# A change to a kernel

A Trainium2 kernel in raw Bass. Each change is traced through the code before it is run; then its result is given, and at the end why.

## The inputs

From the reference program:

~~~python
D_MODEL = 1024
BATCH = 1
SEQ = 2048
DEPTH = 1
CHUNK = 64
N_MIXERS = 3
PLE_DIM = 256
D_FF = 4 * D_MODEL
NORM_EPS = 1e-6
SSM_GROUP = 16
SSM_GROUPS = D_MODEL // SSM_GROUP
SSM_STATE = 64
DT_MIN = 1e-3
DT_MAX = 1e-1
CONV_WIDTH = 3
FOX_HEAD_DIM = 64
FOX_HEADS = D_MODEL // FOX_HEAD_DIM
Q_BLOCK = 128
N_SSM_LAYERS = len(range(0, DEPTH, N_MIXERS))
N_CONV_LAYERS = len(range(1, DEPTH, N_MIXERS))
N_FOX_LAYERS = len(range(2, DEPTH, N_MIXERS))
D_MIX = D_MODEL
EPS = 1e-6
NEG = -1e30
ATT_HEAD_DIM = 64
D_ATT = D_MIX // 4
ATT_HEADS = D_ATT // ATT_HEAD_DIM
ATT_LEFT_CHUNKS = 8
ATT_BAND = (ATT_LEFT_CHUNKS + 1) * CHUNK
MAX_REL = 128
N_REL = 2 * MAX_REL + 1
D_ML = D_MIX // 2
ML_HEADS = 4
ML_HEAD_DIM = D_ML // ML_HEADS
ML_CONV = 4
D_CONV = D_MIX - D_ATT - D_ML
CONV_WIDTH_2 = 31
IN_SIZES = (D_ATT, D_ATT, D_ATT, D_ATT,
            D_ML, D_ML, D_ML, D_ML, D_ML,
            ML_HEADS, ML_HEADS,
            D_CONV, D_CONV, D_CONV)
def setup_inputs(seed=0):
    out = dict(first_inputs(seed))
    for name, value in second_inputs(seed + 1).items():
        if name != "x":
            out[name + "_2"] = value
    return out
def setup_inputs(seed=0):
    import zlib
    import numpy as np
    out = dict(_drawn_inputs(seed))
    spreads = {}
    factors = {'norm_ple': 2.747, 'ssm_lam_re': 8.0, 'ml_b_i_2': 5.173}
    for name, (base, spread) in spreads.items():
        noise = np.random.default_rng([zlib.crc32(name.encode()), seed]).standard_normal(out[name].shape)
        drawn = base * np.exp(spread * noise) if base else spread * noise
        out[name] = __import__('jax').numpy.asarray(drawn.astype(out[name].dtype))
    for name, factor in factors.items():
        out[name] = (out[name] * factor).astype(out[name].dtype)
    return out
~~~

## The kernel

This version passes the check below. Parts that the changes do not touch are left out, as marked.

~~~python
import math
from contextlib import ExitStack
import concourse.bass as bass
from concourse import mybir
ALU = mybir.AluOpType
ACT = mybir.ActivationFunctionType
AX = mybir.AxisListType
F32 = mybir.dt.float32
F32R = mybir.dt.float32r
P = 128
SEQ = 2048
D = 1024
# ... lines 13 to 19 left out
def tools(nc, ctx, line=LINE):
# ... lines 21 to 25 left out
    def sb(name, shape, dt=F32):
        short = -(-nc.sbuf_base // 32) * 32 % line
        if short:
            ctx.enter_context(nc.sbuf_tensor(name + "_pad", [P, (line - short) // 4], F32))
        return ctx.enter_context(nc.sbuf_tensor(name, shape, dt))
    def ps(name, shape):
        return ctx.enter_context(nc.psum_tensor(name, shape, F32))
    def sem(name):
        held.append(nc.alloc_semaphore(name))
        return held[-1]
    return sb, ps, sem
T = 16
NCH = SEQ // T
NP = 32
H = 16
S8 = 8
QP = 4
NQ = NP // QP
QS = 2
# ... lines 45 to 55 stand in the diff
    U, Win, ident = env["U"], env["Win"], env["ident"]
    aT, pw, cst, eps = env["aT"], env["pw"], env["cst"], env["eps"]
    prm = sb("s5_prm", [P, 3, NP])
# ... lines 59 to 74 stand in the diff
    eyeh = sb("s5_eyeh", [P, H])
    zero = sb("s5_zero", [P, (S8 - 1) * H])
    psp = ps("s5_psp", [P, 1536])
    pst = ps("s5_pst", [P, 2, NCH])
    psz = ps("s5_psz", [P, HALF, TB4 * H])
# ... lines 80 to 90 stand in the diff
    ab_ready = [sem("s5_ab_pool"), sem("s5_ab_dve")]
    turned = lambda q: QS * (TURN_ORDER.index(q) + 1)
    psw_full, win_ready = sem("s5_psw_full"), sem("s5_win_ready")
    st_z, st_zero, zero_set, pool_set = sem("s5_st_z"), sem("s5_st_zero"), sem("s5_zero_set"), sem("s5_pool_set")
    maker = lambda q: 0 if q in POOL_Q else 1
    with nc.Block() as block:
        @block.sync
        def _(sp):
            sp.dma_start(prm[:], d["s5_prm"]).then_inc(ld_prm, 16)
# ... lines 100 to 108 stand in the diff
            sp.wait_ge(zero_set, 1)
            for i in range(2):
                sp.dma_start(d["z"][:, i * 512:(i + 1) * 512, 0:(S8 - 1) * H].rearrange("o (a b) n -> (o a) b n", a=P),
                             zero[:, None, :].to_broadcast([P, 4, (S8 - 1) * H])).then_inc(st_zero, 16)
            for hf in range(2):
                sp.wait_ge(z_ready, hf + 1)
                rows = d["z"][0].rearrange("(j g h) n -> g h j n", g=2, h=H)
                for g in range(2):
                    for b in range(TB4):
                        at = (S8 - 1) * H + b * TB4 * H
                        sp.dma_start(rows[g, :, hf * HALF:(hf + 1) * HALF, at:at + TB4 * H],
                                     zs[g * 64 + b * H:g * 64 + (b + 1) * H]).then_inc(st_z, 16)
                sp.wait_ge(st_z, 16 * 2 * TB4 * (hf + 1))
            sp.wait_ge(st_zero, 32)
# ... lines 123 to 135 stand in the diff
            act.activation(w[:, 2], w[:, 1], ACT.Exp).then_inc(act_prm, 1)
            act.wait_ge(dve_prm, 2)
            act.activation(w[:, 8], w[:, 7], ACT.Sin).then_inc(act_prm, 1)
# ... lines 139 to 151 stand in the diff
            def taps(hf):
                act.wait_ge(z_mm, hf + 1)
                if hf:
# ... lines 155 to 176 stand in the diff
            n = [0]
            def then(ins):
                n[0] += 1
                ins.then_inc(chain, 1)
                dve.wait_ge(chain, n[0])
            dve.wait_ge(ld_prm, 64)
            dve.wait_ge(act_prm, 1)
            dve.tensor_tensor(w[:, 1], prm[:, 0], w[:, 0], ALU.mult).then_inc(dve_prm, 1)
# ... lines 185 to 191 left out
            dve.memset(pw[:, 0, :, 0:1], 1.0)
            dve.memset(pw[:, 1, :, 0:1], 0.0)
# ... lines 194 to 198 left out
            dve.reciprocal(w[:, 6], w[:, 5])
            dve.wait_ge(act_prm, 5)
            a1r, a1i = pw[:, 0, :, 1], pw[:, 1, :, 1]
            dve.tensor_tensor(a1r, w[:, 2], w[:, 10], ALU.mult).then_inc(chain, 1)
# ... lines 203 to 205 left out
            while m < T:
                lo = pw[:, :, :, 1:m + 1]
                by_r, by_i = tmp[:, 0:2, :, 0:m], tmp[:, 2:4, :, 0:m]
                dve.tensor_tensor(by_r, lo, pw[:, 0:1, :, m:m + 1].to_broadcast([P, 2, NP, m]), ALU.mult).then_inc(chain, 1)
                n[0] += 1
                then(dve.tensor_tensor(by_i, lo, pw[:, 1:2, :, m:m + 1].to_broadcast([P, 2, NP, m]), ALU.mult))
                hi = pw[:, :, :, m + 1:2 * m + 1]
                dve.tensor_tensor(hi[:, 0], by_r[:, 0], by_i[:, 1], ALU.subtract).then_inc(chain, 1)
# ... lines 214 to 221 stand in the diff
            then(dve.tensor_tensor(w[:, 11], w[:, 5], w[:, 6], ALU.mult))
            then(dve.tensor_tensor(w[:, 3], a1i, lr, ALU.mult))
            then(dve.tensor_tensor(w[:, 4], w[:, 0], li, ALU.mult))
            then(dve.tensor_tensor(w[:, 5], w[:, 3], w[:, 4], ALU.subtract))
            then(dve.tensor_tensor(w[:, 12], w[:, 5], w[:, 6], ALU.mult))
            cr = w[:, 11, :, None].to_broadcast([P, NP, H])
            ci = w[:, 12, :, None].to_broadcast([P, NP, H])
            for i, (v, c) in enumerate(((0, cr), (1, ci), (1, cr), (0, ci))):
                dve.tensor_tensor(tmp[:, i], bst[:, v], c, ALU.mult).then_inc(chain, 1)
                n[0] += 1
            dve.wait_ge(chain, n[0])
            dve.tensor_tensor(tmp[:, 0], tmp[:, 0], tmp[:, 1], ALU.subtract).then_inc(chain, 1)
            n[0] += 1
            then(dve.tensor_tensor(tmp[:, 2], tmp[:, 2], tmp[:, 3], ALU.add))
# ... lines 236 to 241 stand in the diff
                dve.tensor_tensor(t0, v_r, p_r, ALU.mult).then_inc(chain, 1)
                n[0] += 1
                then(dve.tensor_tensor(t1, v_i, p_i, ALU.mult))
                dve.tensor_tensor(re, t0, t1, ALU.subtract).then_inc(chain, 1)
                n[0] += 1
                dve.wait_ge(chain, n[0])
                dve.tensor_tensor(t0, v_r, p_i, ALU.mult).then_inc(chain, 1)
                n[0] += 1
                then(dve.tensor_tensor(t1, v_i, p_r, ALU.mult))
                if negative:
                    return dve.scalar_tensor_tensor(im, t0, -1.0, t1, ALU.mult, ALU.subtract)
                return dve.tensor_tensor(im, t0, t1, ALU.add)
            def factors(hf):
                js = slice(hf * HALF, (hf + 1) * HALF)
                if hf:
                    dve.wait_ge(z_mm, hf)
                dve.tensor_copy(ab4[:, :, :, 0], bb[:, :, js])
                dve.tensor_copy(ca4[:, 0, :, 0], cst[:, 0, js])
                dve.tensor_scalar(ca4[:, 1, :, 0], cst[:, 1, js], -1.0, None, ALU.mult)
                shape = [P, HALF, TB4 - 1, H]
                flat = tmp[:].rearrange("p a j h -> p (a j h)")
                size = HALF * (TB4 - 1) * H
                t0, t1 = (flat[:, i * size:(i + 1) * size].rearrange("p (j t h) -> p j t h", j=HALF, h=H) for i in range(2))
                then(product(ab4[:, 0, :, 1:], ab4[:, 1, :, 1:], [bb[:, r, js, None, :] for r in range(2)],
                             [pw_ps[:, r, js, TB4:3 * TB4 + 1:TB4, None] for r in range(2)], t0, t1, shape, False))
                product(ca4[:, 0, :, 1:], ca4[:, 1, :, 1:], [cst[:, r, js, None, :] for r in range(2)],
                        [pw_ps[:, r, js, 1:TB4, None] for r in range(2)], t0, t1, shape, True).then_inc(fac_made, 1)
                dve.wait_ge(fac_made, hf + 1)
            def inputs(i):
# ... lines 271 to 284 stand in the diff
                then(dve.tensor_tensor(w[:, 13], skip[:, 0], skip[:, 1], ALU.mult))
                then(dve.tensor_tensor(zz[:], eyeh[:, None, :].to_broadcast([P, NP, H]),
                                       w[:, 13, :, None].to_broadcast([P, NP, H]), ALU.mult))
            def taps(hf):
                dve.wait_ge(z_copied, hf + 1)
                for g in range(2):
                    rows = slice(g * 64, g * 64 + H)
                    step = dve.tensor_tensor(zs[rows, :, 0:H], psz[rows, :, 0:H], zz[rows, hf * HALF:(hf + 1) * HALF], ALU.add)
                step.then_inc(z_ready, 1)
            dve.wait_ge(pw_copied, 2)
# ... lines 295 to 327 stand in the diff
            for i in range(2):
# ... lines 329 to 361 stand in the diff
                    pe.wait_ge(z_ready, hf)
                for j in range(HALF):
                    for ri in range(2):
                        for g in range(2):
                            rows = slice(g * 64, (g + 1) * 64)
                            last = pe.matmul(psz[rows, j], ab4[rows, ri, j].rearrange("p b h -> p (b h)"),
                                             ca4[rows, ri, j].rearrange("p a h -> p (a h)"), start=(ri == 0), stop=(ri == 1))
                last.then_inc(z_mm, 1)
            def turn(q):
                e = maker(q)
                i = (POOL_Q, DVE_Q)[e].index(q)
                pe.wait_ge(ab_ready[e], i + 1)
                for jj in range(QS):
                    n = turned(q) - QS + jj
                    if n >= 2:
# ... lines 377 to 395 stand in the diff
        sp.dma_start(mt[s * H:(s + 1) * H],
                     d["z"][0].rearrange("(g h) n -> h g n", h=H)[:, q * 2 * QP:(q + 1) * 2 * QP, lo:lo + T * H]).then_inc(ld_m, 16)
def s5_feedout(dve, env, q, ca, cat, chain, n):
    pw, cst = env["pw"], env["cst"]
    js = slice(q * QP, (q + 1) * QP)
    shape = [P, QP, T, H]
    c_r, c_i = (cst[:, r, js, None, :].to_broadcast(shape) for r in range(2))
    p_r, p_i = (pw[:, r, js, 1:, None].to_broadcast(shape) for r in range(2))
    dve.tensor_tensor(cat[:, 0], c_r, p_r, ALU.mult).then_inc(chain, 1)
    dve.tensor_tensor(cat[:, 1], c_i, p_i, ALU.mult).then_inc(chain, 1)
# ... lines 406 to 408 left out
    dve.tensor_tensor(cat[:, 0], c_r, p_i, ALU.mult).then_inc(chain, 1)
    dve.tensor_tensor(cat[:, 1], c_i, p_r, ALU.mult).then_inc(chain, 1)
# ... lines 411 to 414 left out
def s5_states(nc, env, d, ctx):
    sb, ps, sem = tools(nc, ctx)
    U, Win, aT, xs = env["U"], env["Win"], env["aT"], env["xs"]
    SC, SU = 8, NCH // 8
    t1 = sb("s5_t1", [P, 2, NP, SU])
    t2 = sb("s5_t2", [P, 2, NP, SU])
    ap = sb("s5_ap", [P, 2, NP, SU])
    psx = [ps(f"s5_psx{i}", [P, 2, 2, NCH]) for i in range(4)]
    ld_first = sem("s5_ld_first")
    x_mm, x_copied, chain, pchain = sem("s5_x_mm"), sem("s5_x_copied"), sem("s5_scan"), sem("s5_pool_scan")
    feed, fed = sem("s5_feed"), sem("s5_fed")
    BY_DVE = 22
    ORDER = [*range(BY_DVE // 2, NP // 2), *range(BY_DVE // 2)]
    pss = ps("s5_pss", [P, 2048])
    raw = Win[:].rearrange("p j a b m -> p (j a b m)")
# ... lines 430 to 436 left out
    size = 2 * BY_DVE * SU
    t1_ps, ap_ps = (pss[:, i * size:(i + 1) * size].rearrange("p (r j u) -> p r j u", r=2, j=BY_DVE) for i in range(2))
    at_ps = pss[:, 2 * size:2 * size + 2 * BY_DVE].rearrange("p (r j) -> p r j", r=2)
    with nc.Block() as block:
        @block.sync
        def _(sp):
# ... lines 443 to 451 left out
            sp.wait_ge(ld_first, 16 * S8)
        @block.tensor
        def _(pe):
            for i, j2 in enumerate(ORDER):
                if i >= 4:
                    pe.wait_ge(x_copied, i - 3)
                for jj in range(2):
                    j = 2 * j2 + jj
                    for ri in range(2):
# ... lines 461 to 467 left out
            for n in range(2 * NB * KD):
                i, m = NP // 2 + n, n // 2 % KD
                pe.wait_ge(x_copied, i - 3)
                cols = slice(n // (2 * KD) * TB + n % 2 * (TB // 2), n // (2 * KD) * TB + (n % 2 + 1) * (TB // 2))
# ... lines 472 to 477 left out
        def _(act):
            for i, j2 in enumerate(ORDER):
                act.wait_ge(x_mm, i + 1)
                act.copy(xs[:, :, 2 * j2:2 * j2 + 2, 1:NCH + 1], psx[i % 4][:]).then_inc(x_copied, 1)
            for n in range(2 * NB * KD):
# ... lines 483 to 486 left out
                act.copy(prod[b][:, prod_col(n % 2)], psx[i % 4][:].rearrange("p a b c -> p (a b c)")).then_inc(x_copied, 1)
        def scan(eng, chain, js, copied, first, by_step, by_chunk, t1, ap_of):
            n, pairs = [0], js.stop - js.start
            def then(ins, wait=True):
                n[0] += 1
                ins.then_inc(chain, 1)
                if wait:
                    eng.wait_ge(chain, n[0])
# ... lines 495 to 502 left out
            while m < SU:
                shape = [P, 2, pairs, m]
# ... lines 505 to 511 left out
            shape = [P, 2, pairs, SC]
# ... lines 513 to 516 left out
            shape = [P, 2, pairs, SU]
# ... lines 518 to 522 left out
        def _(dve):
            def first(then):
                js = slice(0, BY_DVE)
# ... lines 526 to 532 left out
        def _(pool):
            js = slice(BY_DVE, NP)
            scan(pool, pchain, js, (NP - BY_DVE) // 2, lambda then: None, lambda r: aT[:, r:r + 1, js, None],
                 lambda r: ap[:, r:r + 1, js], t1[:, :, js], None)
def s5_outputs(nc, env, d, ctx):
    sb, ps, sem = tools(nc, ctx)
    U, AHL, xs, ident = env["U"], env["AHL"], env["xs"], env["ident"]
# ... lines 540 to 548 left out
    y_mm, gelu_done, y_turned, hi_done, lo_done = (sem("s5_" + x) for x in ("y_mm", "gelu_done", "y_turned", "hi_done", "lo_done"))
    st_y = [sem("s5_st_y0"), sem("s5_st_y1")]
    with nc.Block() as block:
# ... lines 552 to 568 left out
        def _(pe):
            def outputs(q):
                if q:
                    pe.wait_ge(ld_m[q % 2], 16 * S8 * ((q + 1) // 2))
# ... lines 573 to 590 left out
            def turn(q):
# ... lines 592 to 604 left out
        def _(act):
            for q in range(NQ + 1):
# ... lines 607 to 615 left out
                if q:
                    r = q - 1
                    for i in range(4):
                        act.wait_ge(y_turned, 4 * r + i + 1)
                        act.copy(by_step(AHL[:, 0, r])[:, 4 * i:4 * i + 4], psq[i][:, :, 0:NCH // 2]).then_inc(hi_done, 1)
        @block.vector
        def _(dve):
# ... lines 623 to 628 left out
            for q in range(NQ):
                if q + 2 < NQ:
                    feedout(q + 2)
                for i in range(4):
# ... lines 633 to 638 left out
                    dve.tensor_copy(by_step(later[:, q % 2])[:, steps], psq[i][:, :, NCH // 2:]).then_inc(lo_done, 1)
def constants(nc, env, ctx):
    sb, ps, sem = tools(nc, ctx)
    env["lasting"] = ctx
    ctx.enter_context(nc.sbuf_tensor("right_pad", [P, nc.sbuf_top % LINE // 4], F32, side="right"))
    env["ident"] = ident = sb("ident", [P, P])
    env["eps"] = eps = sb("eps", [P, 1])
    env["halfpi"] = halfpi = sb("halfpi", [P, 1])
    made = sem("consts_made")
    with nc.Block() as block:
        @block.gpsimd
        def _(pool):
            pool.memset(ident[:], 0.0).then_inc(made, 1)
# ... lines 652 to 654 left out
            pool.affine_select(out=ident[:], in_=ident[:], compare_op=ALU.not_equal, fill=1.0, base=0,
                               pattern=[[-1, P]], channel_multiplier=1)
def s5_stage(nc, env, d):
    with ExitStack() as stage:
        env["held"] = ExitStack()
        at = -(-nc.sbuf_base // 32) * 32
        env["held"].enter_context(nc.sbuf_tensor("to_1k", [P, -at % 1024 // 4], F32))
        env["U"] = env["held"].enter_context(nc.sbuf_tensor("s5_U", [P, 2, 2 * NP, NCH], F32))
# ... lines 663 to 667 left out
        env["aT"] = stage.enter_context(nc.sbuf_tensor("s5_aT", [P, 2, NP], F32))
        env["pw"] = stage.enter_context(nc.sbuf_tensor("s5_pw", [P, 2, NP, T + 1], F32))
        env["cst"] = stage.enter_context(nc.sbuf_tensor("s5_cst", [P, 2, NP, H], F32))
        with ExitStack() as win:
            env["Win"] = win.enter_context(nc.sbuf_tensor("s5_Win", [P, NP, 2, 2, P], F32, side="right"))
            with ExitStack() as ctx:
                s5_setup(nc, env, d, ctx)
            env["xs"] = stage.enter_context(nc.sbuf_tensor("s5_xs", [P, 2, NP, NCH + 1], F32))
# ... lines 676 to 701 left out
TM_COLS = [256, 512, 512, 512]
TM_JOBS = [4, 4, 4, 4]
GATES = 8
G_COLS = TM_COLS[0] + GATES
# ... lines 706 to 708 left out
N_OPS, WB = 14, 2 * P
# ... lines 710 to 723 left out
before = lambda j, by_act: sum(b == by_act for b in BY_ACT[:j])
# ... lines 725 to 749 left out
def dense(nc, env, d, ctx):
    ctx.callback(env["held"].close)
    sb, ps, sem = tools(nc, ctx, 32)
    ident, eps = env["ident"], env["eps"]
# ... lines 754 to 774 left out
    TV = [VS[:, TB + i * (TB + TB // 2):TB + (i + 1) * (TB + TB // 2)] for i in range(2)]
    V = [halves(TV[i][:, TB // 2:]) for i in range(2)]
# ... lines 777 to 781 left out
    CV = nc.alloc_sbuf_tensor_at("CV", [P, 2, TB], F32, offset=x_at + cu_n)
# ... lines 783 to 818 left out
    sq_done, acc_done, ln_done, r_done = sem("sq_done"), sem("acc_done"), sem("ln_done"), sem("r_done")
# ... lines 820 to 832 left out
    ld_x, ld_y, ld_p, ld_g = sem("ld_x"), sem("ld_y"), [sem("ld_p0"), sem("ld_p1")], sem("ld_gains")
# ... lines 834 to 849 left out
        sem(n) for n in ("c1_kept", "u2_kept", "p5_kept", "c11_done", "u3_done", "paired"))
    b12_read, y_raw, t_raw, t_hi, t_lo, t_lo2 = (
        sem(n) for n in ("b12_read", "y_raw", "t_raw", "t_hi", "t_lo", "t_lo2"))
    with nc.Block() as block:
        @block.sync
        def _(sp):
# ... lines 856 to 866 left out
            for tb in range(NB):
# ... lines 868 to 870 left out
                sp.dma_start(X[:], d["x_feat"][:, :, tok:tok + TB].rearrange("k p n -> p k n")).then_inc(ld_x, 16)
# ... lines 872 to 906 left out
        def _(act):
# ... lines 908 to 911 left out
            def hi(w2, s, dst):
                act.wait_ge(raw_loaded[s], 16 * w2 + 16)
                act.copy(dst, WR[s][:]).then_inc(hi_done, 1)
# ... lines 915 to 917 left out
            act.copy(gwh[:], gwr[:]).then_inc(gh_done, 1)
            for s in range(2):
                whi(0, s)
            for tb in range(NB):
# ... lines 922 to 925 left out
                def t_high(rows):
                    for k in rows:
                        act.wait_ge(t_raw, 4 * tb + (2 if k < KD // 2 else 4))
                        act.copy(T_H[:, k], YR[:, k]).then_inc(t_hi, 1)
                def sums_high(n, b):
                    act.wait_ge(wsum_done, 3 * n + 3)
                    act.wait_ge(q6_done, n)
                    act.copy(b["sums"][0][:, 0:2], b["raw"][:, 0:2]).then_inc(wsh_done, 1)
                def last_sum_high(n, b, w):
                    act.wait_ge(raw_free, tb * N_TILE + w + 3)
                    act.wait_ge(q3_done, n)
                    act.copy(b["sums"][0][:, 2], b["raw"][:, 2]).then_inc(wsh_done, 1)
# ... lines 938 to 940 left out
                def keep_first(n, b, slot):
                    act.wait_ge(q1_done, n + 1)
                    act.wait_ge(paired, max(2 * n - 1, 0))
                    act.copy(b["c1"], ps4[slot][:, 1]).then_inc(c1_kept, 1)
# ... lines 945 to 960 left out
                def squares(n, k, count, gain=None):
# ... lines 962 to 964 left out
                    scale = {} if gain is None else {"scale": gain}
# ... lines 966 to 1031 left out
                def group(fg, last):
# ... lines 1033 to 1044 left out
                    def square(f, n, v, dst):
                        act.wait_ge(relu_done, F_SQ * g + n)
                        act.activation(dst, v, ACT.Square).then_inc(v_done, 1)
# ... lines 1048 to 1139 left out
                flat = lambda v: v.rearrange("p a b -> p (a b)")
# ... lines 1141 to 1155 left out
                def take(j):
# ... lines 1157 to 1161 left out
                    elif BY_ACT[j]:
# ... lines 1163 to 1166 left out
                        for i, t in enumerate(tiles_of(g, n)):
                            step = act.activation(V[j % 2][:, i], src[:, i], fn, scale=rsT[:, t:t + 1])
# ... lines 1169 to 1237 left out
        def _(pool):
# ... lines 1239 to 1251 left out
            for tb in range(NB):
# ... lines 1253 to 1294 left out
                def group(fg):
# ... lines 1296 to 1300 left out
                    def weight_sums(q):
                        w, n = WR[q % 2], 16 * g + 4 * q
                        part = lambda i: slice(i * WB, (i + 1) * WB)
# ... lines 1304 to 1365 left out
        def _(dve):
# ... lines 1367 to 1381 left out
            for tb in range(NB):
# ... lines 1383 to 1494 left out
                def group(fg, last):
# ... lines 1496 to 1502 left out
                    def second_t2(i):
                        dve.wait_ge(fl_done, F_LO * g + (2 + i + 1))
                        dve.wait_ge(fh_done, F_HI * g + (5 if i else 3))
                        t1 = TV[i][:, 0:TB // 2]
# ... lines 1507 to 1630 left out
                def convolve(j, i):
# ... lines 1632 to 1639 left out
                    for k in range(M_TAPS):
                        xk = halves(x[:, k:k + TB])
                        dve.wait_ge(mc, m0 + (k + 1))
                        if k == 0:
                            first = m_b[:, i:i + 1, None].to_broadcast([P, 2, HB])
                            step = dve.scalar_tensor_tensor(out[:], xk, m_w[:, i, 0:1], first, ALU.mult, ALU.add)
                        else:
                            step = dve.scalar_tensor_tensor(out[:], xk, m_w[:, i, k:k + 1], out[:], ALU.mult, ALU.add)
                        step.then_inc(conv_out if k == M_TAPS - 1 else mc, 1)
                    dve.tensor_copy(mx_tail[:, i], x[:, tail]).then_inc(mc, 1)
                def add_tap(n):
                    k, t = n // 2, n % 2
                    xk = CU[:, t, k:k + TB]
                    if k == 0:
                        dve.wait_ge(cu_done, CU_INC * tb + 3 * t + 3)
                        step = dve.tensor_scalar(CV[:, t], xk, c_w[:, t, 0:1], c_b[:, t:t + 1], ALU.mult, ALU.add)
                    else:
                        dve.wait_ge(tap, N_TAP * tb + (n - 1))
                        step = dve.scalar_tensor_tensor(CV[:, t], xk, c_w[:, t, k:k + 1], CV[:, t], ALU.mult, ALU.add)
                    step.then_inc(tap, 1)
                taps = 0
                for j in range(N_COPY):
# ... lines 1662 to 1681 left out
                    elif KINDS[j] == "tm":
# ... lines 1683 to 1687 left out
                        flat = lambda v: v[:].rearrange("p a b -> p (a b)")
                        for i, t in enumerate(tiles_of(g, n)):
                            part = slice(i * TM_COLS[g], (i + 1) * TM_COLS[g])
                            step = dve.tensor_scalar(flat(V[j % 2])[:, part], src[:, i, 0:TM_COLS[g]], rsT[:, t:t + 1], None, ALU.mult)
                        if g == 0:
                            ts = slice(2 * n, 2 * n + 2)
                            step = dve.tensor_tensor(gT[:, ts], src[:, :, TM_COLS[0]:G_COLS],
# ... lines 1695 to 1720 left out
        def _(pe):
            def product(out, k_tiles, passes, wait=None):
                for k in range(k_tiles):
                    if wait:
                        wait(k)
                    for i, (l, r) in enumerate(passes(k)):
                        last = pe.matmul(out, l, r, start=(k == 0 and i == 0), stop=(k == k_tiles - 1 and i == 2))
                return last
# ... lines 1729 to 2041 left out
A_HEADS, A_DIM = 4, 64
# ... lines 2043 to 2062 left out
def attention(nc, env, d, ctx):
    sb, ps, sem = tools(nc, ctx)
    ident, eps, rows = env["ident"], env["eps"], env["rows"]
    env["weights"] = ExitStack()
    env["weights"].enter_context(nc.sbuf_tensor("o_w_pad", [P, nc.sbuf_top % 1024 // 4], F32, side="right"))
    env["wh"] = wh = nc.alloc_sbuf_tensor_at("o_wh", [P, KD, D], F32R, offset=nc.sbuf_top)
    env["wl"] = wl = env["weights"].enter_context(nc.sbuf_tensor("o_wl", [P, KD, D], F32R, side="right"))
# ... lines 2070 to 2072 left out
    qk, v, z, bias, gain, blk, sq, rr = (entry.qk, entry.v, entry.z, entry.bias, entry.gain, entry.blk, entry.sq, entry.rr)
# ... lines 2074 to 2094 left out
    sq_done, ms_done, r_done, qk_done = entry.sq_done, entry.ms_done, entry.r_done, entry.qk_done
# ... lines 2096 to 2195 left out
            def copy(u, g):
                act.wait_ge(t_done, 2 * u + g + 1)
                if u >= 2:
                    act.wait_ge(pv_done, u - 1)
                nb = n_keys(u)
                act.copy(pT[:, u % 2, g, 0:nb], t_ps[:, 0:nb * QB].rearrange("p (t n) -> p t n", n=QB)).then_inc(p_done, 1)
            def inverse(i):
                act.wait_ge(var, i + 1)
                if i:
                    act.wait_ge(y_norm, i)
                act.activation(cvr[:], spare[:], ACT.Ln, bias=eps[:]).then_inc(spare_free, 1)
                act.wait_ge(spare_free, spare_var(i) + 1)
                act.activation(cvr[:], cvr[:], ACT.Exp, scale=-0.5).then_inc(cvr_done, 1)
# ... lines 2209 to 2340 left out
M_HEADS = 4
MC = 128
# ... lines 2343 to 2346 left out
LG = 2
# ... lines 2348 to 2353 left out
        _, _, sem = tools(nc, ctx)
        self.at = self.end = at
        self.nc, self.d, self.n = nc, d, M_HEADS * N_MC
        self.A, self.B, self.C, self.E, self.T, self.one = (self.place(f"m_row_{n}", [self.n, MC]) for n in "ABCETO")
# ... lines 2358 to 2363 left out
        self.ld, self.a_done, self.v_done, self.st, self.turned, self.tok_done = (
            sem(f"m_{n}") for n in ("ld_gates", "a_done", "v_done", "st_rows", "turned", "tok_done"))
    def place(self, name, shape):
        self.end, at = self.end + -(-math.prod(shape[1:]) * 4 // LINE) * LINE, self.end
        return self.nc.alloc_sbuf_tensor_at(name, shape, F32, offset=at)
    def load(self, sp):
        H = M_HEADS
# ... lines 2371 to 2402 left out
        A, B, C, E, T, mp = (v[:] for v in (self.A, self.B, self.C, self.E, self.T, self.mp))
        flat = lambda i: self.ends[:, i].rearrange("p h c -> p (h c)")
        def then(ins):
            n[0] += 1
            ins.then_inc(v_done, 1)
            dve.wait_ge(v_done, n[0])
# ... lines 2409 to 2435 left out
        turned = lambda i: tokens_at[:, i * self.n:(i + 1) * self.n].rearrange("p (h c) -> p h c", h=M_HEADS)
# ... lines 2437 to 2457 left out
        _, _, sem = tools(nc, ctx)
# ... lines 2459 to 2463 left out
        self.bias = put("at_bias", [P, A_HEADS, WIN], low + v_n + z_n)
        self.low_end = low + v_n + z_n + bias_n
        self.sq = put("at_sq", [P, 2, QC], at)
        self.blk = put("at_blk", [P, P], at + 2 * QC * 4)
# ... lines 2468 to 2474 left out
        self.g_done, self.blk_set, self.sq_done, self.ms_done, self.ln_done, self.r_done, self.qk_done = (
            sem(f"at_{n}") for n in ("g_done", "blk_set", "sq_done", "ms_done", "ln_done", "r_done", "qk_done"))
# ... lines 2477 to 2483 left out
        at = slice(c * QC, (c + 1) * QC)
# ... lines 2485 to 2497 left out
    def square(self, pool, i):
        if i % 4 == 0:
            pool.wait_ge(self.ld_qk[i // 4], 16)
        if i >= 2:
            pool.wait_ge(self.ms_done, i - 1)
        pool.tensor_tensor(self.sq[:, i % 2], self.rows_of(i), self.rows_of(i), ALU.mult).then_inc(self.sq_done, 1)
# ... lines 2504 to 2508 left out
    def inverse(self, act, i, src, eps):
        act.wait_ge(self.ms_done, i + 1)
        if i >= 2:
            act.wait_ge(self.qk_done, i - 1)
        act.activation(self.rr[:, i % 2], src, ACT.Ln, bias=eps[:]).then_inc(self.ln_done, 1)
        act.wait_ge(self.ln_done, i + 1)
        act.activation(self.rr[:, i % 2], self.rr[:, i % 2], ACT.Exp, scale=-0.5).then_inc(self.r_done, 1)
    def scale(self, dve, i):
        gain = self.gain[:, i % 4 // A_TILES:i % 4 // A_TILES + 1]
        dve.wait_ge(self.r_done, i + 1)
        dve.scalar_tensor_tensor(self.rows_of(i), self.rows_of(i), gain, self.rr[:, i % 2], ALU.mult, ALU.mult).then_inc(self.qk_done, 1)
def mlstm_chunks(nc, env, d, ctx):
    for name, shape in (("o_m", [P, 2, KD, OT]), ("o_z", [P, 2, C_TILES, OT]), ("o_x", [P, 2, KD, OT])):
# ... lines 2522 to 2525 left out
    sb, ps, sem = tools(nc, ctx)
    ident, eps, rows = env["ident"], env["eps"], env["rows"]
    H, R = M_HEADS, rows.n
# ... lines 2529 to 2554 left out
    ssq, ln, rr = (sb(f"m_{n}", [P, 2, H]) for n in ("ssq", "ln", "rr"))
# ... lines 2556 to 2561 left out
    flat = lambda v: v.rearrange("p h n -> p (h n)")
# ... lines 2563 to 2566 left out
    cols = lambda c: slice(c % LG * MC, (c % LG + 1) * MC)
    landed = lambda c: 16 * (c // (2 * LG) + 1)
    names = ("e w wcp qp dm s kt sd kw num upd c neg den rec h hm sq rn r h2 h3 x om").split()
    S = {n: sem(f"m_{n}_done") for n in names}
    (e_done, w_done, wcp_done, qp_done, dm_done, s_done, kt_done, sd_done, kw_done, num_done, upd_done, c_done,
     neg_done, den_done, rec_done, h_done, hm_done, sq_done, rn_done, r_done, h2_done, h3_done, x_done, om_done) = S.values()
# ... lines 2573 to 2753 left out
            def spread(c, i, stop):
                return pe.matmul(flat(e_ps[:]), of_chunk[:, c:c + 1].to_broadcast([P, P]), flat(row_parts[i][:]), start=True, stop=stop)
# ... lines 2756 to 2802 left out
    sb, ps, sem = tools(nc, ctx, 1024)
    ident, wh, wl = env["ident"], env["wh"], env["wl"]
# ... lines 2805 to 2809 left out
    ld_m, ld_x, st = env["ld_m"], env["ld_x"], [sem(f"o_st{s}") for s in range(2)]
    cv_done, gated, mh_done, ml_done, y_done, add_done, turned, xs_copied = (
        sem(f"o_{n}") for n in ("cv_done", "gated", "mh_done", "ml_done", "y_done", "add_done", "turned", "xs_copied"))
# ... lines 2813 to 2913 left out
def tiles(w, cols, k_tiles=None):
# ... lines 2915 to 2970 left out
    for name, shape in shapes.items():
# ... lines 2972 to 3003 left out
~~~

## The check

Each version is built for the chip and then run in the instruction-level simulator with its race detector on. The run must end, and the outputs must be finite and agree with the reference within bounds. A version can fail by a data race, a semaphore race, a deadlock, NaN or inf, wrong values, a read of memory that it has not written, or a refusal by the build. The simulator fills memory that was never written with NaN and refuses most reads of bytes that still belong to an earlier tile.

## Change 1, to the kernel above

~~~diff
--- before.py
+++ after.py
@@ -45,11 +45,14 @@
 NS = NP // QS
 TB4 = 4
 HALF = NP // 2
-POOL_Q = list(range(10))
-DVE_Q = list(range(10, NS))
-FEED = [("square", 12, 20), ("turn", 0), ("square", 20, 24), ("turn", 1), ("turn", 10), ("square", 24, 28), ("turn", 11), ("turn", 2),
-        ("square", 28, 32), ("taps", 0), ("turn", 12), ("turn", 3), ("turn", 13), ("turn", 4), ("turn", 5), ("turn", 6), ("turn", 7),
-        ("taps", 1), ("turn", 14), ("turn", 8), ("turn", 15), ("turn", 9)]
+POOL_Q = list(range(13))
+DVE_Q = list(range(13, NS))
+X_PIECE, X_SLOTS, X_FROM, POWERS_FROM = 2, 4, 10, 28
+N_X = T // X_PIECE
+X_EARLY = 3
+FEED = [("square", 3), ("square", 4), ("turn", 0), ("square", 5), ("turn", 1), ("square", 6), ("turn", 2), ("square", 7), ("inverse",),
+        ("taps", 0), ("turn", 13), ("turn", 3), ("spread",), ("turn", 4), ("turn", 5), ("turn", 6), ("turn", 14), ("taps", 1),
+        ("turn", 7), ("turn", 8), ("turn", 9), ("turn", 15), ("turn", 10), ("turn", 11), ("turn", 12)]
 TURN_ORDER = [step[1] for step in FEED if step[0] == "turn"]
 def s5_setup(nc, env, d, ctx):
     sb, ps, sem = tools(nc, ctx)
@@ -59,16 +62,15 @@
     bst = sb("s5_bst", [P, 2, NP, H])
     gain = sb("s5_gain", [P, NP, H])
     skip = sb("s5_skip", [P, 2, NP])
-    sq = sb("s5_sq", [P, 2, 4 * NCH])
-    blk = sb("s5_blk", [P, P])
-    rms = sb("s5_rms", [P, 2, NCH])
+    ssq, rms, inv = (sb(f"s5_{n}", [P, T]) for n in ("ssq", "rms", "inv"))
+    inv_rows = sb("s5_inv_rows", [P, T, H])
     w = sb("s5_w", [P, 14, NP])
-    pwr = sb("s5_pwr", [P, 2, NP, T])
+    pwr = sb("s5_pwr", [P, 3, NP, T])
     bb = sb("s5_bb", [P, 2, NP, H])
+    bsum = sb("s5_bsum", [P, NP, H])
     ab4 = sb("s5_ab4", [P, 2, HALF, TB4, H])
     ca4 = sb("s5_ca4", [P, 2, HALF, TB4, H])
-    ab = [[sb(f"s5_ab{i}{k}", [P, 2, QS, T, H]) for k in range(2)] for i in range(2)]
-    abt = sb("s5_abt", [P, 2, QS, T, H])
+    ab = [[sb(f"s5_ab{i}{k}", [P, 3, QS, T, H]) for k in range(n)] for i, n in enumerate((2, 1))]
     tmp = sb("s5_tmp", [P, 4, NP, H])
     zs = sb("s5_zs", [P, HALF, TB4 * H])
     zz = gain
@@ -80,11 +82,16 @@
     psw = [ps(f"s5_psw{i}", [P, 4, P]) for i in range(2)]
     pw_ps = psp[:, 0:2 * NP * (T + 1)].rearrange("p (r j t) -> p r j t", r=2, j=NP)
     n_by_dve = len(DVE_Q) * QS
-    pwr_ps = psp[:, 2 * NP * (T + 1):2 * NP * (T + 1) + 2 * n_by_dve * T].rearrange("p (r j t) -> p r j t", r=2, t=T)
+    pwr_ps = psp[:, 2 * NP * (T + 1):2 * NP * (T + 1) + 3 * n_by_dve * T].rearrange("p (r j t) -> p r j t", r=3, t=T)
+    of_win = lambda at, n: Win[:, at:at + n].rearrange("p j a b m -> p (j a b m)")
+    ring = of_win(X_FROM, 4 * X_SLOTS).rearrange("p (i t n) -> p i t n", i=X_SLOTS, t=X_PIECE)
+    in_ring = lambda q: X_FROM - QS < q * QS < X_FROM + 4 * X_SLOTS
+    powers = of_win(POWERS_FROM, 3).rearrange("p (r j t) -> p r j t", r=3, t=T)
     first_by_dve = DVE_Q[0] * QS
-    ld_prm, ld_skip, ld_u = sem("s5_ld_prm"), sem("s5_ld_skip"), [sem(f"s5_ld_u{i}") for i in range(8)]
+    ld_prm, ld_skip, ld_u = sem("s5_ld_prm"), sem("s5_ld_skip"), [sem("s5_ld_u0"), sem("s5_ld_u1")]
+    ld_x = [sem(f"s5_ld_x{i}") for i in range(N_X)]
     act_prm, sq_done, rms_sqrt = sem("s5_act_prm"), sem("s5_sq_done"), sem("s5_rms_sqrt")
-    ss_mm, r_made, blk_set = sem("s5_ss_mm"), sem("s5_r_made"), sem("s5_blk_set")
+    r_made, spread_done = sem("s5_r_made"), sem("s5_spread_done")
     dve_prm, chain, pchain = sem("s5_dve_prm"), sem("s5_chain"), sem("s5_pchain")
     pw_made, pw_copied, bb_made = sem("s5_pw_made"), sem("s5_pw_copied"), sem("s5_bb_made")
     fac_made, z_mm, z_copied, z_ready = sem("s5_fac_made"), sem("s5_z_mm"), sem("s5_z_copied"), sem("s5_z_ready")
@@ -100,9 +107,20 @@
             sp.dma_start(bst[:], d["s5_bc"][:, 0:2]).then_inc(ld_prm, 16)
             sp.dma_start(cst[:], d["s5_bc"][:, 2:4]).then_inc(ld_prm, 16)
             sp.dma_start(gain[:], d["s5_gain"]).then_inc(ld_prm, 16)
-            for i in range(8):
+            def load_x(i):
+                if i >= X_SLOTS:
+                    sp.wait_ge(sq_done, X_PIECE * (i - X_SLOTS + 1))
+                sp.dma_start(ring[:, i % X_SLOTS], d["x_chunk"][:, i * X_PIECE:(i + 1) * X_PIECE]).then_inc(ld_x[i], 16)
+            def load_u(i):
                 hf, gs = i // 4, slice(i % 4 * 16, (i % 4 + 1) * 16)
-                sp.dma_start(U[:, hf, gs], d["x_group"][:, hf, gs]).then_inc(ld_u[i], 16)
+                sp.dma_start(U[:, hf, gs], d["x_group"][:, hf, gs]).then_inc(ld_u[hf], 16)
+            for i in range(N_X - 1):
+                load_x(i)
+            for i in range(2):
+                load_u(i)
+            load_x(N_X - 1)
+            for i in range(2, 8):
+                load_u(i)
             sp.wait_ge(pool_set, 1)
             for g in range(2):
                 sp.dma_start(skip[g * 64:g * 64 + H], d["s5_skip"][g * H:(g + 1) * H]).then_inc(ld_skip, 16)
@@ -123,13 +141,11 @@
         @block.scalar
         def _(act):
             def square(i):
-                piece, part = i // 4, i % 4
-                act.wait_ge(ld_u[piece], 16)
-                if i >= 2:
-                    act.wait_ge(ss_mm, i - 1)
-                gs = piece % 4 * 16 + part * 4
-                act.activation(sq[:, i % 2].rearrange("p (g c) -> p g c", c=NCH), U[:, piece // 4, gs:gs + 4],
-                               ACT.Square).then_inc(sq_done, 1)
+                act.wait_ge(ld_x[i], 16)
+                for n in range(X_PIECE):
+                    t = i * X_PIECE + n
+                    v = ring[:, i % X_SLOTS, n]
+                    act.activation(v, v, ACT.Square, accum_out=ssq[:, t:t + 1]).then_inc(sq_done, 1)
             act.wait_ge(ld_prm, 64)
             act.activation(w[:, 0], prm[:, 2], ACT.Exp).then_inc(act_prm, 1)
             act.wait_ge(dve_prm, 1)
@@ -139,13 +155,13 @@
             act.activation(w[:, 9], w[:, 7], ACT.Abs).then_inc(act_prm, 1)
             act.wait_ge(act_prm, 4)
             act.activation(w[:, 10], w[:, 9], ACT.Sin, scale=-1.0, bias=env["halfpi"][:]).then_inc(act_prm, 1)
-            for i in range(12):
+            for i in range(X_EARLY):
                 square(i)
             act.wait_ge(pw_made, 1)
+            for s in range(T):
+                act.copy(pwr[:, :, :, s], powers[:, :, :, T - 1 - s]).then_inc(pw_copied, 1)
             for r in range(2):
                 act.copy(pw_ps[:, r], pw[:, r]).then_inc(pw_copied, 1)
-            for s in range(T):
-                act.copy(pwr[:, :, :, s], pw[:, :, :, T - 1 - s]).then_inc(pw_copied, 1)
             act.copy(aT[:], pw[:, :, :, T])
             act.wait_ge(pw_copied, 2 + T)
             act.copy(pwr_ps[:], pwr[:, :, first_by_dve:]).then_inc(pw_copied, 1)
@@ -155,22 +171,23 @@
                     act.wait_ge(st_z, 16 * 2 * TB4 * hf)
                 act.copy(zs[:], psz[:]).then_inc(z_copied, 1)
             def turn(q):
+                if in_ring(q):
+                    act.wait_ge(sq_done, T)
                 for jj in range(QS):
                     n = turned(q) - QS + jj
                     act.wait_ge(psw_full, n + 1)
                     act.copy(Win[:, q * QS + jj].rearrange("p a b m -> p (a b) m"), psw[n % 2][:]).then_inc(win_ready, 1)
             def inverse():
-                act.wait_ge(ss_mm, 32)
-                act.activation(rms[:], pst[:], ACT.Sqrt, scale=1.0 / D, bias=eps[:]).then_inc(rms_sqrt, 1)
+                act.wait_ge(sq_done, T)
+                act.activation(rms[:], ssq[:], ACT.Sqrt, scale=1.0 / D, bias=eps[:]).then_inc(rms_sqrt, 1)
             for step, *at in FEED:
                 if step == "square":
-                    for i in range(*at):
-                        square(i)
-                    if at[1] == 32:
-                        inverse()
+                    square(*at)
+                elif step == "inverse":
+                    inverse()
                 elif step == "turn":
                     turn(*at)
-                else:
+                elif step == "taps":
                     taps(*at)
         @block.vector
         def _(dve):
@@ -214,8 +231,11 @@
                 n[0] += 1
                 then(dve.tensor_tensor(hi[:, 1], by_r[:, 1], by_i[:, 0], ALU.add))
                 m *= 2
-            dve.tensor_scalar(w[:, 0], a1r, -1.0, None, ALU.add).then_inc(pw_made, 1)
-            dve.wait_ge(pw_made, 1)
+            then(dve.tensor_scalar(w[:, 0], a1r, -1.0, None, ALU.add))
+            first_r, first_i = pw[:, 0, :, 0:T], pw[:, 1, :, 0:T]
+            dve.tensor_copy(powers[:, 0], first_r)
+            dve.tensor_tensor(powers[:, 1], first_i, first_r, ALU.subtract)
+            dve.scalar_tensor_tensor(powers[:, 2], first_i, -1.0, first_r, ALU.mult, ALU.subtract).then_inc(pw_made, 1)
             then(dve.tensor_tensor(w[:, 3], w[:, 0], lr, ALU.mult))
             then(dve.tensor_tensor(w[:, 4], a1i, li, ALU.mult))
             then(dve.tensor_tensor(w[:, 5], w[:, 3], w[:, 4], ALU.add))
@@ -236,6 +256,7 @@
             dve.tensor_tensor(bb[:, 0], tmp[:, 0], gain[:], ALU.mult).then_inc(bb_made, 1)
             dve.tensor_tensor(bb[:, 1], tmp[:, 2], gain[:], ALU.mult).then_inc(bb_made, 1)
             dve.wait_ge(bb_made, 2)
+            dve.tensor_tensor(bsum[:], bb[:, 0], bb[:, 1], ALU.add).then_inc(bb_made, 1)
             def product(re, im, v, p, t0, t1, shape, negative):
                 v_r, v_i = (v[r].to_broadcast(shape) for r in range(2))
                 p_r, p_i = (p[r].to_broadcast(shape) for r in range(2))
@@ -271,14 +292,15 @@
                 q = DVE_Q[i]
                 js = slice(q * QS, (q + 1) * QS)
                 at = slice(i * QS, (i + 1) * QS)
-                flat = tmp[:].rearrange("p a j h -> p (a j h)")
-                size = QS * T * H
-                t0, t1 = (flat[:, k * size:(k + 1) * size].rearrange("p (j t h) -> p j t h", j=QS, h=H) for k in range(2))
-                if i >= 2:
-                    dve.wait_ge(psw_full, turned(DVE_Q[i - 2]))
-                product(ab[1][i % 2][:, 0], ab[1][i % 2][:, 1], [bb[:, r, js, None, :] for r in range(2)],
-                        [pwr_ps[:, r, at, :, None] for r in range(2)], t0, t1, [P, QS, T, H], False).then_inc(ab_ready[1], 1)
-                dve.wait_ge(ab_ready[1], i + 1)
+                shape = [P, QS, T, H]
+                if i == 0:
+                    dve.wait_ge(bb_made, 3)
+                else:
+                    dve.wait_ge(psw_full, turned(DVE_Q[i - 1]))
+                for k, b in enumerate((bsum[:], bb[:, 0], bb[:, 1])):
+                    step = dve.tensor_tensor(ab[1][0][:, k], b[:, js, None, :].to_broadcast(shape),
+                                             pwr_ps[:, k, at, :, None].to_broadcast(shape), ALU.mult)
+                step.then_inc(ab_ready[1], 1)
             def skips():
                 dve.wait_ge(pool_set, 4)
                 dve.wait_ge(ld_skip, 32)
@@ -295,33 +317,24 @@
             factors(0)
             skips()
             dve.wait_ge(pw_copied, 3 + T)
-            for i in range(4):
-                inputs(i)
+            inputs(0)
             dve.wait_ge(rms_sqrt, 1)
-            dve.reciprocal(pst[:], rms[:]).then_inc(r_made, 1)
-            dve.wait_ge(r_made, 1)
-            for hf in range(2):
+            then(dve.reciprocal(inv[:], rms[:]))
+            dve.tensor_copy(inv_rows[:], inv[:, :, None].to_broadcast([P, T, H])).then_inc(r_made, 1)
+            factors(1)
+            taps(0)
+            inputs(1)
+            def scale(hf):
+                dve.wait_ge(spread_done, 1)
+                dve.wait_ge(ld_u[hf], 64)
                 then(dve.tensor_tensor(U[:, hf], U[:, hf], pst[:, hf, None, :].to_broadcast([P, 2 * NP, NCH]), ALU.mult))
-                if hf == 0:
-                    taps(0)
-                    factors(1)
-            for i in range(4, len(DVE_Q)):
-                inputs(i)
+            scale(0)
             taps(1)
+            inputs(2)
+            scale(1)
         @block.gpsimd
         def _(pool):
-            n = [0]
-            def then(ins):
-                n[0] += 1
-                ins.then_inc(pchain, 1)
-                pool.wait_ge(pchain, n[0])
             pool.memset(skip[:], 0.0).then_inc(pool_set, 1)
-            then(pool.memset(blk[:], 1.0))
-            cols = blk[:].rearrange("p (s h) -> p s h", h=H)
-            then(pool.affine_select(out=cols, in_=cols, compare_op=ALU.is_ge, fill=0.0, base=0,
-                                    pattern=[[-H, P // H], [0, H]], channel_multiplier=1))
-            pool.affine_select(out=cols, in_=cols, compare_op=ALU.is_ge, fill=0.0, base=H - 1,
-                               pattern=[[H, P // H], [0, H]], channel_multiplier=-1).then_inc(blk_set, 1)
             pool.memset(zero[:], 0.0).then_inc(zero_set, 1)
             pool.memset(eyeh[:], 0.0).then_inc(pool_set, 1)
             pool.wait_ge(pool_set, 2)
@@ -329,33 +342,24 @@
                 pool.affine_select(out=eyeh[:], in_=eyeh[:], compare_op=ALU.not_equal, fill=1.0, base=-64 * i,
                                    pattern=[[-1, H]], channel_multiplier=1).then_inc(pool_set, 1)
                 pool.wait_ge(pool_set, 3 + i)
-            pool.wait_ge(bb_made, 2)
-            pool.wait_ge(pw_copied, 2 + T)
+            pool.wait_ge(bb_made, 3)
+            pool.wait_ge(pw_copied, T)
             for i, q in enumerate(POOL_Q):
                 js = slice(q * QS, (q + 1) * QS)
                 shape = [P, QS, T, H]
-                b_r, b_i = (bb[:, r, js, None, :].to_broadcast(shape) for r in range(2))
-                p_r, p_i = (pwr[:, r, js, :, None].to_broadcast(shape) for r in range(2))
-                pool.tensor_tensor(abt[:, 0], b_r, p_r, ALU.mult).then_inc(pchain, 1)
-                n[0] += 1
-                then(pool.tensor_tensor(abt[:, 1], b_i, p_i, ALU.mult))
                 if i >= 2:
                     pool.wait_ge(psw_full, turned(POOL_Q[i - 2]))
-                then(pool.tensor_tensor(ab[0][i % 2][:, 0], abt[:, 0], abt[:, 1], ALU.subtract))
-                pool.tensor_tensor(abt[:, 0], b_r, p_i, ALU.mult).then_inc(pchain, 1)
-                n[0] += 1
-                then(pool.tensor_tensor(abt[:, 1], b_i, p_r, ALU.mult))
-                pool.tensor_tensor(ab[0][i % 2][:, 1], abt[:, 0], abt[:, 1], ALU.add).then_inc(ab_ready[0], 1)
-                pool.wait_ge(ab_ready[0], i + 1)
+                for k, b in enumerate((bsum[:], bb[:, 0], bb[:, 1])):
+                    step = pool.tensor_tensor(ab[0][i % 2][:, k], b[:, js, None, :].to_broadcast(shape),
+                                              pwr[:, k, js, :, None].to_broadcast(shape), ALU.mult)
+                step.then_inc(ab_ready[0], 1)
         @block.tensor
         def _(pe):
-            pe.wait_ge(blk_set, 1)
-            def square(i):
-                pe.wait_ge(sq_done, i + 1)
-                for g in range(4):
-                    last = pe.matmul(pst[:, i // 16], blk[:], sq[:, i % 2, g * NCH:(g + 1) * NCH],
-                                     start=(i % 16 == 0 and g == 0), stop=(i % 16 == 15 and g == 3))
-                last.then_inc(ss_mm, 1)
+            def spread():
+                pe.wait_ge(r_made, 1)
+                for hf in range(2):
+                    last = pe.matmul(pst[:, hf], inv_rows[:, hf * S8:(hf + 1) * S8].rearrange("p s h -> p (s h)"), ident[:], start=True, stop=True)
+                last.then_inc(spread_done, 1)
             def taps(hf):
                 pe.wait_ge(fac_made, hf + 1)
                 if hf:
@@ -377,19 +381,17 @@
                         pe.wait_ge(win_ready, n - 1)
                     for hf in range(2):
                         for ri in range(2):
-                            last = pe.transpose(psw[n % 2][:, 2 * hf + ri],
-                                                ab[e][i % 2][:, ri, jj, hf * S8:(hf + 1) * S8].rearrange("p s h -> p (s h)"), ident[:])
+                            for k in (0, 2 - ri):
+                                rows = ab[e][i % len(ab[e])][:, k, jj, hf * S8:(hf + 1) * S8].rearrange("p s h -> p (s h)")
+                                last = pe.matmul(psw[n % 2][:, 2 * hf + ri], rows, ident[:], start=(k == 0), stop=(k > 0))
                     last.then_inc(psw_full, 1)
-            for i in range(12):
-                square(i)
             for step, *at in FEED:
-                if step == "square":
-                    for i in range(*at):
-                        square(i)
-                elif step == "turn":
+                if step == "turn":
                     turn(*at)
-                else:
+                elif step == "taps":
                     taps(*at)
+                elif step == "spread":
+                    spread()
 def s5_load(sp, d, q, mt, ld_m):
     for s in range(S8):
         lo = (S8 - 1 - s) * H
~~~

### Trace

1. Hunks in order.
- Constants: POOL_Q is 0..12, DVE_Q 13..15; ring constants; new FEED.
- Buffers: `sq`, `blk`, `abt` go; `ssq`, `rms`, `inv` [P,16], `inv_rows`, `bsum` arrive; `pwr` gets 3 planes; `ab` becomes 2+1 buffers of 3 planes.
- PSUM `pwr_ps` gets 3 planes; `ring` and `powers` alias `Win`; semaphores `ld_x[8]`, `ld_u[2]`, `spread_done` replace others.
- SP: `load_x`/`load_u`.
- ACT: `square` with `accum_out`; the pw copies are reordered; `turn` waits on `sq_done`; `inverse` reads `ssq`.
- DVE: fills `powers`, `bsum`, a three-product `inputs`, and a new main sequence.
- Pool: mask work removed, three products per q, waits changed.
- PE: `square` becomes `spread`; `turn` sums two matmuls.

2. Do the aliases in `Win` collide? One j holds 2·2·128 = 512 floats. The ring takes j 10..25, 8192 floats = 4·2·1024. `powers` takes j 28..30, 1536 = 3·32·16. They are disjoint. Drains `Win[:, q * QS + jj]` hit the ring for q = 5..12, and `X_FROM - QS < q * QS < X_FROM + 4 * X_SLOTS` (8 < 2q < 26) gives exactly 5..12, guarded by `act.wait_ge(sq_done, T)`. q = 14 and 15 write 28..31 from ACT, which read `powers` itself and then passed `act.wait_ge(pw_copied, 2 + T)`. Closed.

3. Ring reuse: `load_x(4)` waits `sq_done` 2, that is square(0); `load_x(6)` waits 6, met by the three early squares; `load_x(7)` waits 8, met by square(3) in FEED. SP is then free for the loads of U. Each `ld_x[i]` has one DMA, so 16 means landed. `ld_u[hf]` is waited at the full 64 from four DMAs, so no partial count can meet it. Whether `d["x_chunk"]` is declared lies in left-out lines and is not judged.

4. Arithmetic: planes are p_r, p_i − p_r and −p_i − p_r. `ab` planes are (b_r+b_i)p_r, b_r(p_i−p_r), −b_i(p_i+p_r). For ri = 0, k in (0, 2): b_r·p_r − b_i·p_i. For ri = 1, k in (0, 1): b_r·p_i + b_i·p_r. Both are right. The pair runs start on k = 0 and stop on the other, with no other group opened between them in that bank, so the PSUM page's `first_mm` clearing harms no open partial sum.

5. `spread`: stationary `inv_rows` is [c, (s h)], moving is `ident`, so pst[(s h), c] = inv[c, hf·8+s]. The two start=True matmuls share one bank, but per the Trainium skill's PSUM page a first matmul clears bits, not data, and neither half accumulates further. The values fit the old layout.

6. Now the ACT reorder. New order after `act.wait_ge(pw_made, 1)`:
- `act.copy(pwr[:, :, :, s], powers[:, :, :, T - 1 - s]).then_inc(pw_copied, 1)` for s = 0..15, giving 1..16;
- `act.copy(pw_ps[:, r], pw[:, r]).then_inc(pw_copied, 1)`, giving 17 and 18;
- `pwr_ps`, giving 19.

Before the change the `pw_ps` copies gave 1 and 2. Who waits on this semaphore?
- Pool: `pool.wait_ge(pw_copied, T)`, 16, so all of `pwr` is in place. It was adjusted.
- DVE before `inputs(0)`: `dve.wait_ge(pw_copied, 3 + T)`, 19. Right.
- DVE before `factors(0)`: `dve.wait_ge(pw_copied, 2)`. It stands at line 294; the hunks cover 271..284 and then begin at 295 with `factors(0)`, so the line is unchanged.

7. What does that wait now guarantee? At 2, only s = 0 and s = 1 of `pwr` are copied. `factors(0)` then reads `pw_ps[:, r, js, TB4:3 * TB4 + 1:TB4, None]` and `pw_ps[:, r, js, 1:TB4, None]`. Those PSUM bytes are written by the 17th and 18th ACT copies. Is there another edge from ACT to DVE in between? After the `powers` writes, DVE runs the w chain, the four tmp products, `bb` and `bsum`, waiting only on `chain` and `bb_made`, both DVE's own increments. `act_prm` 5 was earlier than `pw_made`. The `fac_made` wait inside `factors` is again DVE's own. No edge covers the copies into `pw_ps`.

8. Would timing hide it? By the cost table, 16 ACT copies of 96 elements take about 267 ns each, some 4.3 µs, plus the two 544-element copies, while DVE's work before `factors(0)` is about the same length. ACT can also be late through its early squares, which wait for `ld_x`. Either order can occur. If the copy comes later, the read sees unwritten PSUM or shares the bank with ACT's write; if it happens to come first, the order still rests on nothing. A race detector that goes by semaphore edges reports the ACT write against the DVE read in either order, unless the run already fails at the read of unwritten PSUM.

9. Remaining places. Feed order: turned(13) = 8, turned(14) = 18 → both are QS·(index+1) with TURN_ORDER 0,1,2,13,3,4,5,6,14; index of 13 is 3 (8) and of 14 is 8 (18). DVE `inputs(1)` waits 8, reached after PE taps(0) and turn(13), which need only `inputs(0)` and `factors(0)`. `spread` needs `r_made`, given before `factors(1)`. PE taps(1) needs `factors(1)` and `z_ready` 1, both earlier on DVE than `scale(0)`. `inputs(2)` waits turned(14), whose buffer came from `inputs(1)`. No cycle appears.

10. Space: `pwr_ps` ends at 1088 + 3·6·16 = 1376 ≤ 1536. In SBUF, `sq`, `blk`, `abt` and the smaller `rms` free about 9.5 KiB, against roughly 7 KiB of growth in `pwr`, `ab`, `bsum` and `inv_rows`. Pool's reads are all SBUF, which the rules allow.

11. Same-engine reads: `powers` reads `pw` after `then(dve.tensor_scalar(w[:, 0] ...` waited. `inv_rows` reads `inv` behind `then`. `bsum` reads `bb` after `bb_made` 2, and `inputs(0)` waits 3. These hold.

12. Weighing: the stale threshold in step 6 is certain on every schedule and lies early in the setup. An unwritten PSUM read is possible only if ACT is slower, so it ranks second. The forecast is a data race between ACT's copies into `pw_ps` and DVE's reads in `factors(0)`.

Verdict before the run: it fails with a data race (chance of passing: 4 in 100).

### Result

The version failed with a data race.

~~~text
PsumBankConflict: PSUM bank conflict (core 0): DVE READ(s5_psp) and the earlier Activation WRITE(s5_psp) both use PSUM bank 0, partitions 0-31, and nothing orders them: the earlier instruction is Activation instruction #28 and engine DVE is only synchronized with Activation instructions through #13.
Prior Instruction I-163 : ACT TensorCopy out=[dt.float32@s5_psp_set:[[1536, 128], [1, 544]]] in=[dt.float32@s5_pw_set:[[1088, 128], [1, 544]]]  update:S[s5_pw_copied]++1
Current Instruction I-353 : DVE TensorTensor out=[dt.float32@s5_tmp_set:[[2048, 128], [1, 768]]] in=[dt.float32@s5_bb_set:[[1024, 128], [16, 16], [0, 3], [1, 16]], dt.float32@s5_psp_set+4:[[1536, 128], [17, 16], [4, 3], [0, 16]]] op=AluOpType.mult  update:S[s5_chain]++1
~~~

## Trying a fix

Steps 6 and 7 already found this. Activation #28 (I-163) is the first `pw_ps` copy, increment 17; DVE's `dve.wait_ge(pw_copied, 2)` covers Activation only through #13, the second `pwr` copy. I-353 in `factors(0)` reads `s5_psp`. The wait has to count 2 + T.

~~~diff
--- before.py
+++ after.py
@@ -314,5 +314,5 @@
                     step = dve.tensor_tensor(zs[rows, :, 0:H], psz[rows, :, 0:H], zz[rows, hf * HALF:(hf + 1) * HALF], ALU.add)
                 step.then_inc(z_ready, 1)
-            dve.wait_ge(pw_copied, 2)
+            dve.wait_ge(pw_copied, 2 + T)
             factors(0)
             skips()
~~~

Count 18 includes both `pw_ps` copies, so DVE reads them only afterwards. The copies need only `pw_made`, which DVE gives earlier, so no cycle arises. Increment 19 follows ACT's own wait for 18, and its copy writes bank 2, while `factors(0)` reads banks 0 and 1. The other waits, 16 and 19, match their copies. The remaining risk is a fault that this early stop hid, in the new PE sums, the ring, or the left-out `x_chunk` declaration. Chance of passing: 85 in 100.

The patched version passed the check.

The run confirms the raised wait in the simulator; the patched version was not run on a chip. It cures the fault. Unlike in the kernel before the change, `factors(0)` now also waits for the 16 `pwr` copies, which it does not read; the order of ACT's copies is another place to mend. "The copies need only `pw_made`" is false: on ACT they also follow the early squares, which wait for `ld_x[0]` to `ld_x[2]`, and the `pwr` copies. SP issues those three loads without waiting for `sq_done`, so there is still no cycle.

## Why change 1 failed

The rule is in the code: a threshold on `pw_copied` counts ACT copies by their place in the issue order. In the kernel before the change the two `pw_ps` copies came first, so a wait for 2 protected `factors(0)`.

A run on the chip could go wrong (not tried): the skill page on PSUM says ACT and VectorE on one bank and quadrant at once raise `PSUM_COLLISION` and return wrong data; an early DVE read would take old PSUM contents.

The trace in hindsight. Steps 6 and 7 decided it: the counts 16, 17, 18 and 19 recount correctly. Step 9 is false where it says taps(0) and turn(13) "need only `inputs(0)` and `factors(0)`": turn(13) follows turns 0, 1 and 2 on PE, so it also needs Pool's `ab_ready[0]` up to 3, and its n = 6 and 7 need `win_ready` 5 and 6 from ACT. Its conclusion of no cycle stands, and the patched version's run agrees. Step 8's unwritten read is the same fault, and the patched version lacks it. Step 3 left the declaration of `x_chunk` open; the build of change 1 already settled it.

To carry over. When a change adds, removes or reorders increments of one counting semaphore, recompute for every waiter, including those the diff does not print, which instructions its threshold now covers.
